# A change to a kernel

A Trainium2 kernel in raw Bass for eight cores. Each change is traced through the code before it is run; then its result is given, and at the end why.

## The inputs

From the reference program:

~~~python
D_MODEL = 1024
BATCH = 1
SEQ = 2048
DEPTH = 1
MIX_WIDTH = D_MODEL
ATTN_WIDTH = MIX_WIDTH // 2
POOL_WIDTH = MIX_WIDTH - ATTN_WIDTH
DIFF_HEADS = 4
DIFF_HEAD_DIM = ATTN_WIDTH // (2 * DIFF_HEADS)
DIFF_V_DIM = 2 * DIFF_HEAD_DIM
POOL_WINDOWS = (2, 4, 8, 16)
POOL_GROUPS = len(POOL_WINDOWS)
POOL_GROUP_DIM = POOL_WIDTH // POOL_GROUPS
MEM_LEN = 256
CROSS_HEADS = 4
CROSS_HEAD_DIM = D_MODEL // CROSS_HEADS
D_FF = 4 * D_MODEL
ROPE_THETA = 10000.0
EPS = 1e-6
Q_BLOCK = 128
NEG_INF = -1e30
IN_COLS = 3 * ATTN_WIDTH + POOL_WIDTH
kernel_name = 'hymba_diffattn_pool_crossmem_layer'
_drawn_inputs = setup_inputs
def setup_inputs(seed: int = 0) -> dict:
    key = jax.random.key(seed)
    ks = jax.random.split(key, 24)
    L, D = DEPTH, D_MODEL
    return {
        'x': jax.random.normal(ks[0], (BATCH, SEQ, D), jnp.float32),
        'mem': jax.random.normal(ks[1], (BATCH, MEM_LEN, D), jnp.float32),
        'norm_mix_pre': _gain(ks[2], (L, D)),
        'w_in': _nrm(ks[3], (L, D, IN_COLS), D),
        'lambda_q1': 0.1 * jax.random.normal(ks[4], (L, DIFF_HEAD_DIM), jnp.float32),
        'lambda_k1': 0.1 * jax.random.normal(ks[5], (L, DIFF_HEAD_DIM), jnp.float32),
        'lambda_q2': 0.1 * jax.random.normal(ks[6], (L, DIFF_HEAD_DIM), jnp.float32),
        'lambda_k2': 0.1 * jax.random.normal(ks[7], (L, DIFF_HEAD_DIM), jnp.float32),
        'subln_gain': _gain(ks[8], (L, DIFF_V_DIM)),
        'pool_w': _nrm(ks[9], (L, POOL_GROUPS, POOL_GROUP_DIM, POOL_GROUP_DIM), POOL_GROUP_DIM),
        'pool_scale': 1.0 + 0.1 * jax.random.normal(ks[10], (L, POOL_WIDTH), jnp.float32),
        'w_out': _nrm(ks[11], (L, MIX_WIDTH, D), MIX_WIDTH),
        'norm_mix_post': _gain(ks[12], (L, D)),
        'norm_cross_pre': _gain(ks[13], (L, D)),
        'norm_mem': _gain(ks[14], (L, D)),
        'w_cq': _nrm(ks[15], (L, D, D), D),
        'w_ckv': _nrm(ks[16], (L, D, 2 * D), D),
        'w_co': _nrm(ks[17], (L, D, D), D),
        'norm_cross_post': _gain(ks[18], (L, D)),
        'norm_mlp_pre': _gain(ks[19], (L, D)),
        'w_up': _nrm(ks[20], (L, D, D_FF), D),
        'w_down': _nrm(ks[21], (L, D_FF, D), D_FF),
        'norm_mlp_post': _gain(ks[22], (L, D)),
    }
def setup_inputs(seed=0):
    import zlib
    import numpy as np
    out = dict(_drawn_inputs(seed))
    spreads = {}
    factors = {'lambda_k1': 3.617,
     'lambda_q2': 3.838,
     'subln_gain': 5.472,
     'norm_mix_post': 3.946,
     'norm_cross_pre': 4.543,
     'norm_mem': 3.268,
     'norm_cross_post': 47.537,
     'norm_mlp_pre': 56.551,
     'norm_mlp_post': 85.33}
    for name, (base, spread) in spreads.items():
        noise = np.random.default_rng([zlib.crc32(name.encode()), seed]).standard_normal(out[name].shape)
        drawn = base * np.exp(spread * noise) if base else spread * noise
        out[name] = __import__('jax').numpy.asarray(drawn.astype(out[name].dtype))
    for name, factor in factors.items():
        out[name] = (out[name] * factor).astype(out[name].dtype)
    return out
~~~

## The kernel

This version passes the check below. Parts that the changes do not touch are left out, as marked.

~~~python
from contextlib import ExitStack
import math
import numpy as np
import concourse.bass as bass
from concourse import mybir
F32 = mybir.dt.float32
F32R = mybir.dt.float32r
ALU = mybir.AluOpType
ACT = mybir.ActivationFunctionType
AX = mybir.AxisListType
CORES = 8
P = 128
D = 1024
S = 2048
KD = D // P
TILES = S // P
X_HALVES = (slice(0, KD // 2), slice(KD // 2, KD))
HEADS = 4
HD = 64
# ... lines 20 to 27 left out
CH = 4
CHD = D // CH
MEM = 256
MT = MEM // P
# ... lines 32 to 34 left out
BANK = 512
TOK = 2 * P
UNIT = 2048
W_K, W_V, W_Q, W_U = range(4)
Q_AFTER, U_AFTER = 2, 3
ROTATIONS = [("k", t) for t in range(Q_AFTER + 1)] + [("q", 0), ("q", 1)] + [("k", t) for t in range(Q_AFTER + 1, TILES)]
ROTATION = {what: n for n, what in enumerate(ROTATIONS)}
MIX_ORDER = (2, 3, 0, 1)
FFU = FF // 256
STEPS = ([("ck", h) for h in range(CH)] + [("mix", n) for n in MIX_ORDER] + [("cv", 0), ("cv", 1)]
         + [("cq", h) for h in range(CH)] + [("cv", 2), ("cv", 3)] + [("co", n) for n in range(KD // 2)] + [("up", 0)]
         + [s for i in range(1, FFU) for s in (("up", i), ("down", i - 1))] + [("down", FFU - 1)])
# ... lines 47 to 53 stand in the diff
    return sum(raw_slot(i) == raw_slot(j) for i in range(j + 1))
# ... lines 55 to 75 stand in the diff
def chunk_before(at):
    return max((n for n in range(at) if CHUNK_BANK[n] == CHUNK_BANK[at]), default=None)
def combines_after(h, r, n):
    return h + 1 if r == 0 else HEADS + 2 * h + n // 2 + 1
# ... lines 80 to 92 left out
SQUARES = (KEY_ROWS[:Q_AFTER + 1] + [("own", n) for n in range(3)] + KEY_ROWS[Q_AFTER + 1:]
           + [(norm, r) for norm in ("mix_z", "mix_x", "co_z", "co_x", "mlp_z") for r in range(2)])
STAT = {what: n for n, what in enumerate(SQUARES)}
STATS = len(SQUARES)
NORM_STAT = STAT["mix_z", 0]
def product(pe, out, w_hi, w_lo, x_hi, x_lo, start, stop):
    pe.matmul(out, w_hi, x_lo, start=start, stop=False)
    pe.matmul(out, w_hi, x_hi, start=False, stop=False)
    return pe.matmul(out, w_lo, x_hi, start=False, stop=stop)
# ... lines 102 to 109 left out
def f32(ap):
    return ap.bitcast(F32)
def build(nc, a, out):
    with ExitStack() as stack:
        def sb(name, shape, dtype=F32):
# ... lines 115 to 118 left out
        first = (nc.sbuf_base + 31) // 32 * 32
        KEYS, VALUES, WORK, SIDE = (first + 4 * sum(sizes[:n]) for n in range(4))
        sb("regions", [P, sum(sizes)])
        def place(name, region, at, *shape, dtype=F32):
            return shaped(nc.alloc_sbuf_tensor_at(name, [P, int(np.prod(shape))], dtype, offset=region + 4 * at)[:, :], shape)
        def w_place(part, what, k):
            at = {"hi": 0, "lo": BANK}[part]
# ... lines 126 to 128 left out
        w_hi, w_lo = ([[w_place(part, what, k) for k in range(KD)] for what in range(4)] for part in ("hi", "lo"))
# ... lines 130 to 134 left out
        own_rows = place("own_rows", SIDE, 7680, 3, D)
        kst = place("kst", KEYS, 0, COMPS, TILES, P, dtype=F32R)
# ... lines 137 to 144 stand in the diff
        q1 = [place(f"q1_{r}", SIDE, 7680 + 2048 * r, 2, HEADS, P, dtype=F32R) for r in range(2)]
        q2 = [place(f"q2_{r}", SIDE, 8704 + 2048 * r, 2, HEADS, P, dtype=F32R) for r in range(2)]
# ... lines 147 to 158 left out
        d_hi = in_keys("d_hi", 4, 0, GROUPS, TOK, dtype=F32R)
        d_lo = in_keys("d_lo", 5, 0, GROUPS, TOK, dtype=F32R)
# ... lines 161 to 183 stand in the diff
        ckT_hi = place("ckT_hi", KEYS, 0, KD, MEM, dtype=F32R)
        ckT_lo = place("ckT_lo", KEYS, 2048, KD, MEM, dtype=F32R)
        cv_hi = place("cv_hi", KEYS, 4096, MT, D, dtype=F32R)
        cv_lo = place("cv_lo", KEYS, 6144, MT, D, dtype=F32R)
        at = sb("attention_small", [P, 256])
# ... lines 189 to 217 left out
        cos = [tables[:, HD * b:HD * (b + 1)] for b in range(2)]
        sin = [tables[:, HD * (2 + b):HD * (3 + b)] for b in range(2)]
        ident = sb("ident", [P, P])
        ones = sb("ones", [P, P])
        sub_gain = sb("sub_gain", [P, VD])
        gain_mix_pre = sb("gain_mix_pre", [P, KD])
        gain_mem = sb("gain_mem", [P, KD])
# ... lines 225 to 233 left out
        rstd = sb("rstd", [P, STATS])
# ... lines 235 to 239 left out
        ps = stack.enter_context(nc.psum_tensor("banks", [P, 8, BANK], F32))
# ... lines 241 to 249 left out
        ms_done, eps_done, rstd_done = sem("ms_done"), sem("eps_done"), sem("rstd_done")
        q_mm, u_mm, k_mm, v_mm = sem("q_mm"), sem("u_mm"), sem("k_mm"), sem("v_mm")
        diag_done, spread_mm, spread_copied = sem("diag_done"), sem("spread_mm"), sem("spread_copied")
        rope_step, rope_done = sem("rope_step"), sem("rope_done")
        qT_mm, q_hi_done, q_lo_done = sem("qT_mm"), sem("q_hi_done"), sem("q_lo_done")
        kT_mm, k_hi_done, k_lo_done = sem("kT_mm"), sem("k_hi_done"), sem("k_lo_done")
        x_raw_in, x_raw_1_in, x_row_in = sem("x_raw_in"), sem("x_raw_1_in"), sem("x_row_in")
        tables_in = [sem(f"tables_in{b}") for b in range(2)]
        x_hi_done, x_lo_done, v_copied = sem("x_hi_done"), sem("x_lo_done"), sem("v_copied")
# ... lines 259 to 262 left out
        mask_in, memT_in = sem("mask_in"), sem("memT_in")
        m_normed, mT_hi_done, mT_lo_done = sem("m_normed"), sem("mT_hi_done"), sem("mT_lo_done")
        scores_mm, chunk_maxed, shift_done, exp_done = (sem("scores_mm"), sem("chunk_maxed"), sem("shift_done"),
                                                        sem("exp_done"))
        factor_step, combined = sem("factor_step"), sem("combined")
        aT_mm, aT_copied, value_mm = sem("aT_mm"), sem("aT_copied"), sem("value_mm")
        o_copied, o_sq_done, o_mean_step, o_rstd_done, o_normed = (
            sem("o_copied"), sem("o_sq_done"), sem("o_mean_step"), sem("o_rstd_done"), sem("o_normed"))
        oT_mm, oT_hi_done, oT_lo_done = sem("oT_mm"), sem("oT_hi_done"), sem("oT_lo_done")
        raw_in = [sem(f"raw_in{s}") for s in range(RAWS + 1)]
        ring_hi_done, ring_lo_done, step_mm, half_mm = (sem("ring_hi_done"), sem("ring_lo_done"), sem("step_mm"),
                                                        sem("half_mm"))
        ck_hi_done, ck_lo_done = sem("ck_hi_done"), sem("ck_lo_done")
# ... lines 276 to 292 left out
        U_BANK = (3, 4, 5, 6)
# ... lines 294 to 300 stand in the diff
        TALL_BANK = {"ck": (2, 2, 2, 2), "cv": (6, 7, 4, 5), "cq": (4, 5, 6, 7), "up": (0, 1, 6, 7)}
# ... lines 302 to 316 left out
        def raw_rows(t):
            return x_raw_1 if t == 1 else x_raw
# ... lines 319 to 321 left out
        with nc.Block() as block:
            @block.sync
            def _(sp):
# ... lines 325 to 388 left out
                sp.wait_ge(x_lo_done, 2 * TILES)
# ... lines 390 to 403 stand in the diff
                for j in range(5):
                    unit_load(j)
                sp.wait_ge(scores_mm, TOTAL_CHUNKS)
# ... lines 407 to 426 left out
            def _(pool):
# ... lines 428 to 430 left out
                def inverse_rms(n, rows=P):
# ... lines 432 to 436 left out
                    pool.tensor_tensor(rstd[:rows, col], mean_eps[:rows, col], minus_half[:rows, 0:1], ALU.pow
                                       ).then_inc(rstd_done, 1)
                for n in range(NORM_STAT):
                    inverse_rms(n, 2 * HALO if n == STAT["own", 2] else P)
# ... lines 441 to 452 stand in the diff
                    pool.wait_ge(o_mean_step, 2 + 2 * h + 2)
# ... lines 454 to 478 left out
            def _(act):
# ... lines 480 to 491 left out
                def own_split(n):
                    ks = slice(2 * n, 2 * n + 2)
# ... lines 494 to 498 left out
                def row_square(what):
                    act.wait_ge(x_row_in, 16 * (KEY_ROWS.index(what) + 1))
                    square(STAT[what], x_row, x_row)
                def x_split(t):
                    if t == 1:
# ... lines 504 to 513 stand in the diff
                    for c in range(2):
# ... lines 515 to 519 left out
                def k_high(t):
                    act.wait_ge(kT_mm, t + 1)
                    for c in range(2):
                        part = slice(c * HD, (c + 1) * HD)
                        done = act.activation(kst[part, c:COMPS:2, t], by_block(ps[part, 2]), ACT.Copy)
                    done.then_inc(k_hi_done, 1)
                def value_copy(step):
                    n = VS[step]
                    act.wait_ge(aT_mm, n + 1)
                    if n >= 2:
                        act.wait_ge(value_mm, n - 1)
                    act.activation(aT(step), by_block(ps[:, AT_BANK]), ACT.Copy).then_inc(aT_copied, 1)
                def exps(row):
                    h, r, c = row
                    i = ROW[row]
                    act.wait_ge(shift_done, i + 1)
                    if c == 0 and h >= 2:
# ... lines 537 to 546 stand in the diff
                        bank = CHUNK_BANK[first_chunk(i) + n]
# ... lines 548 to 553 stand in the diff
                    act.activation(o_junk, o_n[:, r, h * VD:(h + 1) * VD], ACT.Square, accum_out=o_sq[:, r, h:h + 1]
                                   ).then_inc(o_sq_done, 1)
                def gap(t, what):
                    row, moved, _ = gap_after(t, what)
                    if moved:
                        value_copy(moved)
                    if row:
                        exps(row)
                def o_copy(h):
                    act.wait_ge(value_mm, VS[h, 1, 3] + 1)
                    act.activation(o_n[:, 1, h * VD:(h + 1) * VD], ps[:, O_BANK, :VD], ACT.Copy).then_inc(o_copied, 1)
                    act.wait_ge(o_copied, h + 2)
                    o_squares(1, h)
                def tall_high(kind, n, dst, done, scale=1.0):
                    act.wait_ge(step_mm, AT[kind, n] + 1)
# ... lines 569 to 582 stand in the diff
                act.wait_ge(const_done, 1)
                act.activation(minus_half[:], ones[:, :HEADS], ACT.Copy, scale=-0.5).then_inc(const_done, 1)
# ... lines 585 to 587 left out
                x_split(1)
# ... lines 589 to 607 stand in the diff
                        act.activation(own_rstd_b, ps[:, SPREAD_BANK, :OWN], ACT.Copy).then_inc(spread_copied, 1)
# ... lines 609 to 626 left out
                    if t == 6:
                        act.wait_ge(pooled_step, 3)
                        act.activation(d_hi, pooled.rearrange("p g r n -> p g (r n)"), ACT.Copy).then_inc(d_hi_done, 1)
                    if t == 7:
                        act.wait_ge(y_mm, 1)
                        for g in range(GROUPS):
                            done = act.activation(y_hi[:, g], ps[:, 6 + g // 2, g % 2 * TOK:(g % 2 + 1) * TOK],
# ... lines 634 to 656 stand in the diff
                    if late_keys(t - 1):
# ... lines 658 to 688 stand in the diff
                        o_copy(HEADS - 1)
# ... lines 690 to 783 left out
            def _(dve):
# ... lines 785 to 789 left out
                def own_low(n):
                    ks = slice(2 * n, 2 * n + 2)
                    dve.wait_ge(own_hi_done, n + 1)
                    dve.tensor_tensor(own_lo[:, ks], own_raw[:, ks], f32(own_hi[:, ks]), ALU.subtract
                                      ).then_inc(own_lo_done, 1)
# ... lines 795 to 801 stand in the diff
                    scale, half = rstd[:, stat:stat + 1], HD // 2
                    dve.wait_ge(rstd_done, stat + 1)
# ... lines 804 to 819 left out
                def q_low(r):
                    dve.wait_ge(q_hi_done, r + 1)
                    dve.wait_ge(q2_zeroed, 2)
                    for c in range(2):
                        part = slice(c * HD, (c + 1) * HD)
                        done = dve.scalar_tensor_tensor(q2[r][part, c], by_block(ps[part, Q_BANK[r]]), HD ** -0.5,
                                                        f32(q1[r][part, c]), ALU.mult, ALU.subtract)
                    done.then_inc(q_lo_done, 1)
                def k_low(t):
                    dve.wait_ge(k_hi_done, t + 1)
                    for c in range(2):
                        part, other = slice(c * HD, (c + 1) * HD), slice((1 - c) * HD, (2 - c) * HD)
                        done = dve.tensor_tensor(kst[other, c:COMPS:2, t], by_block(ps[part, 2]),
                                                 f32(kst[part, c:COMPS:2, t]), ALU.subtract)
                    done.then_inc(k_lo_done, 1)
# ... lines 835 to 864 left out
                def diagonal(target, stat, rows=P):
                    dve.wait_ge(rstd_done, stat + 1)
                    dve.tensor_scalar(target, ident[:rows, :rows], rstd[:rows, stat:stat + 1], None, ALU.mult
                                      ).then_inc(diag_done, 1)
# ... lines 869 to 887 left out
                def combine(h, r):
                    at = 3 * (HEADS * r + h)
# ... lines 890 to 894 left out
                    dve.wait_ge(factor_step, at + 2)
                    dve.tensor_scalar(factor[:, r, h:h + 1], inverse[:, r, h:h + 1], sums[:, r, h, 0:1], minus_lam[:],
                                      ALU.mult, ALU.mult).then_inc(factor_step, 1)
                    dve.wait_ge(factor_step, at + 3)
                    for n in range(0, CHUNKS[r], 2):
# ... lines 900 to 905 stand in the diff
                        row_max(row)
                    if what == W_K and t > FIRST_GAP and not late_keys(t - 1):
                        k_low(t - 1)
                    if row and row[2] == 1:
                        combine(row[0], 0)
                def normed(n):
                    return (0, slice(0, HEADS), 0) if n == 1 else (1, slice(n - 2, n - 1), n - 1)
                def o_mean_square(r, heads, at):
                    l0 = sums[:, r, heads, 0]
                    dve.scalar_tensor_tensor(o_eps[:, r, heads], l0, EPS, l0, ALU.mult, ALU.mult).then_inc(o_mean_step, 1)
                    dve.wait_ge(o_mean_step, 2 * at + 1)
                    dve.wait_ge(o_sq_done, HEADS * r + heads.stop)
                    dve.scalar_tensor_tensor(o_mean[:, r, heads], o_sq[:, r, heads], 1.0 / VD, o_eps[:, r, heads],
                                             ALU.mult, ALU.add).then_inc(o_mean_step, 1)
                def o_gain(r, heads, at):
                    dve.wait_ge(o_rstd_done, at + 1)
                    for h in range(heads.start, heads.stop):
                        mine = o_n[:, r, h * VD:(h + 1) * VD]
                        done = dve.scalar_tensor_tensor(mine, mine, o_rstd[:, r, h:h + 1], sub_gain[:], ALU.mult, ALU.mult)
                    done.then_inc(o_normed, 1)
                dve.wait_ge(gain_in, 16)
                x_low(0)
                w_low(W_K, range(KD // 2))
# ... lines 929 to 935 stand in the diff
                        w_low(W_U)
                        dve.wait_ge(small_in, 16 * 7)
                        dve.wait_ge(q_mm, KD)
                        for r in range(2):
                            rotate(ROTATION["q", r], Q_BANK[r], STAT["own", r], own_cos[:, r], own_sin[:, r])
# ... lines 941 to 956 stand in the diff
                        for n in range(4):
# ... lines 958 to 977 left out
                    if t == 7:
                        dve.wait_ge(y_hi_done, 1)
                        for g in range(GROUPS):
                            done = dve.scalar_tensor_tensor(
# ... lines 982 to 986 left out
                    gap(t, W_K)
# ... lines 988 to 1007 stand in the diff
                                      ).then_inc(ring_lo_done, 1)
                def tall_low(kind, n, dst, hi, hi_done, done, scale=1.0):
                    dve.wait_ge(hi_done, n + 1)
                    dve.scalar_tensor_tensor(dst, tall_bank(kind, n).rearrange("p (d s) -> p d s", d=2), scale, f32(hi),
# ... lines 1012 to 1032 stand in the diff
                    o_gain(*normed(n))
                    low(n + 1)
# ... lines 1035 to 1040 left out
                def add_normed(r, nth, kind, norm, gain, z, scale=1.0, between=None):
                    stat = STAT[norm, r]
# ... lines 1043 to 1146 left out
            def _(pe):
                def project(t, what, bank, done, ks=range(KD)):
                    for k in ks:
                        if what == W_K and k % (KD // 2) == 0:
# ... lines 1151 to 1163 stand in the diff
                        pe.wait_ge(w_lo_done, KD * W_Q + k + 1)
                        for r in range(2):
# ... lines 1166 to 1191 left out
                def k_transpose(t):
                    pe.wait_ge(rope_done, ROTATION["k", t] + 1)
                    if t:
                        pe.wait_ge(k_lo_done, t)
                    else:
                        pe.wait_ge(small_in, 16 * 7)
                    transpose_rotated(2, rotated[ROTATION["k", t] % 2]).then_inc(kT_mm, 1)
                def scores(row, ns=None):
                    h, r, c = row
                    i = ROW[row]
                    for n in ns or range(CHUNKS[r]):
                        at = first_chunk(i) + n
                        bank, before = CHUNK_BANK[at], chunk_before(at)
                        if before is not None:
# ... lines 1206 to 1211 stand in the diff
                def transpose(step):
                    h, r, n = step
                    s = VS[step]
                    pe.wait_ge(combined, combines_after(h, r, n))
# ... lines 1216 to 1230 left out
                def gap(t, what):
                    row, moved, used = gap_after(t, what)
                    if used:
                        values(used)
                    if row:
                        scores(row)
                    if moved:
                        transpose(moved)
                pe.wait_ge(const_done, 1)
                for _ in range(WARM_UP):
                    pe.matmul(ps[:, SPREAD_BANK, :P], ones[:], ones[:], start=True, stop=True)
# ... lines 1242 to 1248 stand in the diff
                        for r in range(2):
                            n = ROTATION["q", r]
                            pe.wait_ge(rope_done, n + 1)
# ... lines 1252 to 1277 stand in the diff
                        k_transpose(0)
# ... lines 1279 to 1289 left out
                    if t == FIRST_GAP:
                        pe.wait_ge(k_lo_done, FIRST_GAP)
# ... lines 1292 to 1297 stand in the diff
                def tall(kind, n, x_hi, x_lo, amid={}):
                    hi, lo = unit(AT[kind, n], KD)
                    for i in range(2):
                        cols = slice(i * P, (i + 1) * P)
                        for k in range(KD):
                            if (i, k) in amid:
                                amid[i, k]()
                            last = product(pe, tall_bank(kind, n)[:, i * TOK:(i + 1) * TOK], hi[:, k, cols], lo[:, k, cols],
                                           x_hi[:, k], x_lo[:, k], start=(k == 0), stop=(k == KD - 1))
                    last.then_inc(step_mm, 1)
# ... lines 1308 to 1328 left out
                def transpose_rows(norm, r, count_unit=False):
                    for _, bank, ks in xt_groups(norm, r):
                        pe.wait_ge(x_new, 4 * norm + 2 * r + ks[-1] // 4 + 1)
                        for i, k in enumerate(ks):
                            last = pe.transpose(ps[:, bank, i * P:(i + 1) * P], x_own[:, r, k * P:(k + 1) * P], ident[:])
                            if count_unit and k == 0:
                                last.then_inc(step_mm, 1)
                        last.then_inc(xT_mm, 1)
                def differences(h, ns):
                    for n in ns:
                        step = (h, 1, n)
# ... lines 1340 to 1363 stand in the diff
                wide("mix", MIX_ORDER[0], y_hi, y_lo, MIX_ORDER[0] % 2 * 2, True)
                pe.wait_ge(o_normed, HEADS + 1)
                pe.wait_ge(ck_lo_done, CH)
# ... lines 1367 to 1496 left out
    cos, sin = rope_tables()
# ... lines 1498 to 1534 left out
~~~

## The check

Each version is built for the chip and then run in the instruction-level simulator with its race detector on. The run must end, and the outputs must be finite and agree with the reference within bounds. A version can fail by a data race, a semaphore race, a deadlock, NaN or inf, wrong values, a read of memory that it has not written, or a refusal by the build. The simulator fills memory that was never written with NaN and refuses most reads of bytes that still belong to an earlier tile.

## Change 1, to the kernel above

~~~diff
--- before.py
+++ after.py
@@ -47,7 +47,8 @@
 AT = {step: s for s, step in enumerate(STEPS)}
 RING = 4
 RAWS = 3
-EARLY_RAWS = (3, 0, 1, 0, 1)
+EARLY_RAWS = (2, 3, 2, 3, 2, 3)
+KEY_SLOT = RING + 1
 def raw_slot(j):
     return EARLY_RAWS[j] if j < len(EARLY_RAWS) else j % RAWS
 def raw_uses(j):
@@ -55,21 +56,23 @@
 def ring_slot(j):
     if j >= AT["up", 0]:
         return (j - AT["up", 0] - 1) % (RING + 1)
-    return 2 + j % 2 if j < CH else j % RING
+    if j < CH:
+        return 3 if j % 2 else KEY_SLOT
+    return j % RING
 ROWS = [(h, r, c) for r in range(2) for h in range(HEADS) for c in range(2)]
 ROW = {row: i for i, row in enumerate(ROWS)}
 CHUNKS = (2, 4)
 A_CHUNKS = 2 * HEADS * CHUNKS[0]
 TOTAL_CHUNKS = A_CHUNKS + 2 * HEADS * CHUNKS[1]
 AT_BANK, O_BANK = 6, 7
-A_BANKS, FIRST_BANKS, B_BANKS = (3, 4, 5), (3, 4, 5, 0, AT_BANK, O_BANK, 1, 3), (4, 5, 0, 1, 3)
+A_BANKS, FIRST_BANKS, B_BANKS = (3, 4, 5), (5, 0, 3, 4, AT_BANK, 2, 5, 0), (4, 1, 3, 5, 0)
 CHUNK_BANK = ([A_BANKS[n % len(A_BANKS)] for n in range(A_CHUNKS)] + list(FIRST_BANKS)
               + [B_BANKS[n % len(B_BANKS)] for n in range(TOTAL_CHUNKS - A_CHUNKS - len(FIRST_BANKS))])
 VALUE_STEPS = [(h, r, n) for r in range(2) for h in range(HEADS) for n in range(CHUNKS[r])]
 VS = {step: n for n, step in enumerate(VALUE_STEPS)}
 A_STEPS = VS[0, 1, 0]
 WARM_UP = 14
-LAST_VALUES = 5
+TAIL = TILES - 3
 FIRST_GAP = 8
 def first_chunk(i):
     return sum(CHUNKS[r] for _, r, _ in ROWS[:i])
@@ -137,8 +140,9 @@
         v_all = place("v_all", VALUES, 0, TILES, AW)
         x_raw = place("x_raw", SIDE, 0, KD, P)
         x_raw_1 = place("x_raw_1", VALUES, 0, KD, P)
-        x_hi = [place(f"x_hi{b}", SIDE, 2048 + 2048 * b, KD, P, dtype=F32R) for b in range(2)]
-        x_lo = [place(f"x_lo{b}", SIDE, 3072 + 2048 * b, KD, P, dtype=F32R) for b in range(2)]
+        x_at = (2048, 4096, 7680)
+        x_hi = [place(f"x_hi{b}", SIDE, at, KD, P, dtype=F32R) for b, at in enumerate(x_at)]
+        x_lo = [place(f"x_lo{b}", SIDE, at + 1024, KD, P, dtype=F32R) for b, at in enumerate(x_at)]
         x_row = place("x_row", SIDE, 1024, D)
         rotated = [place(f"rotated{b}", SIDE, 6144 + BANK * b, COMPS, HD) for b in range(2)]
         rope_b = place("rope_b", SIDE, 7168, COMPS, HD)
@@ -161,23 +165,23 @@
         pw_raw = in_keys("pw_raw", 6, 0, GROUPS, P)
         pw_hi = in_keys("pw_hi", 6, BANK, GROUPS, P, dtype=F32R)
         pw_lo = in_keys("pw_lo", 7, 0, GROUPS, P, dtype=F32R)
-        mem_diag = place("mem_diag", SIDE, 7680, 2, P)
-        mem_rstd_b = place("mem_rstd_b", SIDE, 7936, MEM)
+        mem_diag = place("mem_diag", WORK, 6144, 2, P)
+        mem_rstd_b = place("mem_rstd_b", WORK, 6400, MEM)
         o_n = place("o_n", SIDE, 8192, 2, AW)
         o_junk = place("o_junk", SIDE, 9216, VD)
         keys_tail = place("keys_tail", KEYS, 0, COMPS, S)[:, :, S - BANK:]
         e0_a = [keys_tail[:, 2 * b:2 * b + 2] for b in range(2)]
         e1_a = keys_tail[:, 4:6]
         aT_a = [by_block(keys_tail[:, 6 + s]) for s in range(2)]
-        e0_b = [place(f"e0_b{b}", SIDE, 4096 * (1 - b), 4, BANK) for b in range(2)]
-        e1_b = place("e1_b", SIDE, 2048, 4, BANK)
+        e0_b = [place(f"e0_b{b}", region, 0, 4, BANK) for b, region in enumerate((WORK, SIDE))]
+        e1_b = place("e1_b", WORK, 2048, 4, BANK)
         aT_b = [place(f"aT_b{s}", SIDE, 6144 + BANK * s, 4, P) for s in range(2)]
         mem_raw = place("mem_raw", SIDE, 0, KD, MEM)
         mT_hi = place("mT_hi", WORK, 4096, KD, MEM, dtype=F32R)
         mT_lo = place("mT_lo", WORK, 6144, KD, MEM, dtype=F32R)
         raws = [place(f"raws{s}", *at, UNIT) for s, at in
                 enumerate(((WORK, 8192), (WORK, 10240), (SIDE, 4096), (SIDE, 2048)))]
-        ring_place = ((KEYS, 8192), (KEYS, 12288), (WORK, 0), (WORK, 12288), (WORK, 4096))
+        ring_place = ((KEYS, 8192), (KEYS, 12288), (WORK, 0), (WORK, 12288), (WORK, 4096), (WORK, 8192))
         ring_hi = [place(f"ring_hi{s}", region, at, UNIT, dtype=F32R) for s, (region, at) in enumerate(ring_place)]
         ring_lo = [place(f"ring_lo{s}", region, at + UNIT, UNIT, dtype=F32R)
                    for s, (region, at) in enumerate(ring_place)]
@@ -294,7 +298,9 @@
         Q_BANK = (6, 7)
         SPREAD_BANK = 7
         def k_bank(t):
-            return 5 if t == 1 else 0
+            return {1: 5, TILES - 2: 3, TILES - 1: 4}.get(t, 0)
+        def x_buffer(t):
+            return 2 if t == TILES - 1 else t % 2
         def v_bank(t):
             return 4 if t == 1 else 1
         WIDE_BANK = {"mix": (0, 4), "co": (6, 0), "down": (2, 4)}
@@ -390,14 +396,12 @@
                 sp.wait_ge(ms_done, NORM_STAT)
                 sp.dma_start(mem_raw, a["memT"]).then_inc(memT_in, 16)
                 def unit_load(j):
-                    if j == 0:
-                        sp.wait_ge(v_mm, TILES - 1)
-                    elif j <= 2:
-                        sp.wait_ge(v_mm, TILES)
-                    elif j <= 4:
+                    if j <= 1:
+                        sp.wait_ge(v_mm, TILES - 2 + j)
+                    elif j <= 5:
                         sp.wait_ge(ring_lo_done, j - 1)
-                    elif j == 5:
-                        sp.wait_ge(aT_mm, VS[2, 1, 3] + 1)
+                    elif j <= 7:
+                        sp.wait_ge(step_mm, CH - 1)
                     else:
                         sp.wait_ge(ring_lo_done, j - RAWS + 1)
                     sp.dma_start(raws[raw_slot(j)], a["stream"][j]).then_inc(raw_in[raw_slot(j)], 16)
@@ -441,12 +445,6 @@
                     if n == STAT["own", 2]:
                         for r in range(2):
                             pool.memset(f32(q2[r]), 0.0).then_inc(q2_zeroed, 1)
-                pool.wait_ge(mT_hi_done, 1)
-                pool.tensor_tensor(mT_lo[:, :KD // 2], mem_raw[:, :KD // 2], f32(mT_hi[:, :KD // 2]), ALU.subtract
-                                   ).then_inc(mT_lo_done, 1)
-                pool.wait_ge(ring_hi_done, 1)
-                pool.tensor_tensor(ring_lo[ring_slot(0)], raws[raw_slot(0)], f32(ring_hi[ring_slot(0)]), ALU.subtract
-                                   ).then_inc(ring_lo_done, 1)
                 pool.wait_ge(o_mean_step, 2)
                 pool.tensor_tensor(o_rstd[:, 0], o_mean[:, 0], minus_half[:], ALU.pow).then_inc(o_rstd_done, 1)
                 for h in range(HEADS):
@@ -504,10 +502,12 @@
                         act.wait_ge(x_raw_1_in, 16)
                     else:
                         act.wait_ge(x_raw_in, 16 * max(t, 1))
-                    if t >= 2:
+                    if t == TILES - 1:
+                        act.wait_ge(scores_mm, A_CHUNKS)
+                    elif t >= 2:
                         act.wait_ge(v_mm, t - 1)
                     for ks in X_HALVES:
-                        act.activation(x_hi[t % 2][:, ks], raw_rows(t)[:, ks], ACT.Copy).then_inc(x_hi_done, 1)
+                        act.activation(x_hi[x_buffer(t)][:, ks], raw_rows(t)[:, ks], ACT.Copy).then_inc(x_hi_done, 1)
                 def q_high(r):
                     act.wait_ge(qT_mm, r + 1)
                     act.wait_ge(ms_done, STAT["own", 2] + 1)
@@ -537,10 +537,8 @@
                         act.wait_ge(aT_mm, VS[h - 2, r, CHUNKS[r] - 1] + 1)
                     if c == 1 and h:
                         act.wait_ge(combined, combines_after(h - 1, r, CHUNKS[r] - 1))
-                    if (h, r, c) == (0, 1, 0):
-                        act.wait_ge(v_mm, TILES)
-                    if (h, r, c) == (0, 1, 1):
-                        act.wait_ge(ring_lo_done, 1)
+                    if (h, r) == (0, 1):
+                        act.wait_ge(k_mm, TILES)
                     if (h, r, c) == (1, 1, 0):
                         act.wait_ge(mT_lo_done, 2)
                     for n in range(CHUNKS[r]):
@@ -548,6 +546,16 @@
                         act.activation((e0(h, r) if c == 0 else e1(r))[:, n], ps[:, bank], ACT.Exp,
                                        bias=minus_max[:, i:i + 1], accum_out=part_sum[:, 2 * h + r, c, n:n + 1]
                                        ).then_inc(exp_done, 1)
+                def v_copy(t):
+                    act.wait_ge(v_mm, t + 1)
+                    stat = STAT["key", t]
+                    act.wait_ge(rstd_done, stat + 1)
+                    act.activation(v_all[:, t], ps[:, v_bank(t)], ACT.Copy, scale=rstd[:, stat:stat + 1]).then_inc(v_copied, 1)
+                def m_high(n):
+                    ks = slice(n * 4, n * 4 + 4)
+                    act.wait_ge(m_normed, n * 4 + 4)
+                    act.wait_ge(k_mm, TILES)
+                    act.activation(mT_hi[:, ks], mem_raw[:, ks], ACT.Copy).then_inc(mT_hi_done, 1)
                 def o_squares(r, h):
                     if r or h:
                         act.wait_ge(o_sq_done, HEADS * r + h)
@@ -569,14 +577,15 @@
                     act.activation(dst, tall_bank(kind, n), ACT.Copy, scale=scale).then_inc(done, 1)
                 def split(j):
                     act.wait_ge(raw_in[raw_slot(j)], 16 * raw_uses(j))
-                    if j == 0:
-                        act.wait_ge(k_mm, TILES)
-                    elif j == 1:
+                    if j <= 1:
                         act.wait_ge(v_mm, TILES)
                     elif j < CH:
                         act.wait_ge(step_mm, j - 1)
                     elif j < CH + 2:
                         act.wait_ge(scores_mm, first_chunk(ROW[j - 2, 1, 1] + 1))
+                    elif j == CH + 2:
+                        act.wait_ge(combined, combines_after(HEADS - 1, 1, 3))
+                        act.wait_ge(aT_mm, VS[2, 1, 3] + 1)
                     else:
                         act.wait_ge(step_mm, j - RING + (j < AT["up", 0]))
                     act.activation(ring_hi[ring_slot(j)], raws[raw_slot(j)], ACT.Copy).then_inc(ring_hi_done, 1)
@@ -589,19 +598,19 @@
                 w_split(W_K, range(KD // 2, KD))
                 row_square(("key", 0))
                 w_split(W_V)
-                for t in range(TILES):
+                for t in range(TAIL):
                     if t == Q_AFTER:
                         w_split(W_Q)
                         row_square(("key", t))
                     if t == U_AFTER:
                         w_split(W_U)
                         row_square(("key", t))
-                    if 1 <= t < TILES - 1:
+                    if 1 <= t:
                         x_split(t + 1)
                     if t == Q_AFTER + 1:
                         for r in range(2):
                             q_high(r)
-                    if Q_AFTER < t < TILES - 1:
+                    if Q_AFTER < t:
                         row_square(("key", t + 1))
                     if t == U_AFTER + 1:
                         act.wait_ge(spread_mm, 1)
@@ -634,23 +643,7 @@
                                                   ACT.Copy, scale=pool_scale[:, g:g + 1])
                         done.then_inc(y_hi_done, 1)
                     gap(t, W_K)
-                    if t == TILES - 2:
-                        act.wait_ge(spread_mm, 2)
-                        act.activation(mem_rstd_b, ps[:, AT_BANK, :MEM], ACT.Copy).then_inc(spread_copied, 1)
-                    if t == TILES - 1:
-                        act.wait_ge(k_mm, TILES)
-                        for n in range(2):
-                            ks = slice(n * 4, n * 4 + 4)
-                            act.wait_ge(m_normed, n * 4 + 4)
-                            act.activation(mT_hi[:, ks], mem_raw[:, ks], ACT.Copy).then_inc(mT_hi_done, 1)
-                            if n == 0:
-                                k_high(t - 1)
-                        split(0)
-                        k_high(t)
-                    act.wait_ge(v_mm, t + 1)
-                    stat = STAT["key", t]
-                    act.wait_ge(rstd_done, stat + 1)
-                    act.activation(v_all[:, t], ps[:, v_bank(t)], ACT.Copy, scale=rstd[:, stat:stat + 1]).then_inc(v_copied, 1)
+                    v_copy(t)
                     if t == 0:
                         row_square(("key", 1))
                     gap(t, W_V)
@@ -658,31 +651,48 @@
                         k_high(t - 1)
                     if ("mem", t + 1 - MEM_AFTER) in STAT:
                         row_square(("mem", t + 1 - MEM_AFTER))
-                    if t == TILES - 2:
-                        act.wait_ge(value_mm, A_STEPS)
-                        act.activation(o_n[:, 0], ps[:, O_BANK], ACT.Copy).then_inc(o_copied, 1)
+                x_split(TILES - 2)
+                row_square(("key", TILES - 2))
+                gap(TAIL, W_K)
+                x_split(TILES - 1)
+                row_square(("key", TILES - 1))
+                k_high(TILES - 4)
+                k_high(TILES - 3)
+                k_high(TILES - 2)
+                act.wait_ge(spread_mm, 2)
+                act.activation(mem_rstd_b, ps[:, AT_BANK, :MEM], ACT.Copy).then_inc(spread_copied, 1)
+                v_copy(TILES - 3)
+                k_high(TILES - 1)
+                m_high(0)
+                exps((0, 1, 0))
+                v_copy(TILES - 2)
+                m_high(1)
+                exps((0, 1, 1))
+                v_copy(TILES - 1)
+                act.wait_ge(value_mm, A_STEPS)
+                act.activation(o_n[:, 0], ps[:, O_BANK], ACT.Copy).then_inc(o_copied, 1)
+                split(0)
+                for h in range(1, HEADS + 1):
+                    if h == HEADS:
+                        split(HEADS)
+                        tall_high("ck", h - 1, ckT_hi[:, 2 * h - 2:2 * h], ck_hi_done)
+                    value_copy((h - 1, 1, 0))
+                    if h >= 2:
+                        o_copy(h - 2)
+                    value_copy((h - 1, 1, 1))
+                    if h == 1:
                         act.wait_ge(o_copied, 1)
                         for head in range(HEADS):
                             o_squares(0, head)
-                for h in range(HEADS + 1):
-                    if h:
-                        value_copy((h - 1, 1, 0))
-                        if h >= 2:
-                            o_copy(h - 2)
-                        value_copy((h - 1, 1, 1))
                     if h < HEADS:
                         exps((h, 1, 0))
-                        if h:
-                            split(h + 1)
                         exps((h, 1, 1))
-                        if h == 0:
-                            split(1)
-                        if h == 0:
+                        split(h)
+                        if h == 1:
                             act.wait_ge(scores_mm, first_chunk(ROW[0, 1, 1] + 1))
-                        tall_high("ck", h, ckT_hi[:, 2 * h:2 * h + 2], ck_hi_done)
-                    if h:
-                        value_copy((h - 1, 1, 2))
-                        value_copy((h - 1, 1, 3))
+                        tall_high("ck", h - 1, ckT_hi[:, 2 * h - 2:2 * h], ck_hi_done)
+                    value_copy((h - 1, 1, 2))
+                    value_copy((h - 1, 1, 3))
                 for j in range(HEADS + 1, HEADS + 4):
                     split(j)
                     if j == HEADS + 1:
@@ -795,7 +805,7 @@
                 def x_low(t):
                     for n, ks in enumerate(X_HALVES):
                         dve.wait_ge(x_hi_done, 2 * t + n + 1)
-                        dve.tensor_tensor(x_lo[t % 2][:, ks], raw_rows(t)[:, ks], f32(x_hi[t % 2][:, ks]), ALU.subtract
+                        dve.tensor_tensor(x_lo[x_buffer(t)][:, ks], raw_rows(t)[:, ks], f32(x_hi[x_buffer(t)][:, ks]), ALU.subtract
                                           ).then_inc(x_lo_done, 1)
                 def rotate(n, bank, stat, cos_t, sin_t):
                     source = ps[:, bank].rearrange("p (c d) -> p c d", d=HD)
@@ -900,6 +910,14 @@
                         mine = e0(h, r)[:, n:n + 2]
                         dve.scalar_tensor_tensor(mine, e1(r)[:, n:n + 2], factor[:, r, h:h + 1], mine,
                                                  ALU.mult, ALU.add).then_inc(combined, 1)
+                def rotate_key(t):
+                    dve.wait_ge(k_mm, t + 1)
+                    dve.wait_ge(tables_in[t % 2], 32 * (t // 2 + 1))
+                    rotate(ROTATION["k", t], k_bank(t), STAT["key", t], cos[t % 2], sin[t % 2])
+                def m_norm(ks):
+                    for k in ks:
+                        dve.scalar_tensor_tensor(mem_raw[:, k], mem_raw[:, k], gain_mem[:, k:k + 1], mem_rstd_b,
+                                                 ALU.mult, ALU.mult).then_inc(m_normed, 1)
                 def gap(t, what):
                     row, _, _ = gap_after(t, what)
                     if row:
@@ -929,7 +947,7 @@
                 x_low(1)
                 w_low(W_K, range(KD // 2, KD))
                 w_low(W_V)
-                for t in range(TILES):
+                for t in range(TAIL):
                     if t == Q_AFTER:
                         w_low(W_Q)
                     if t == U_AFTER:
@@ -941,16 +959,14 @@
                         diagonal(diag[:, 0], STAT["own", 0])
                         diagonal(diag[:, 1], STAT["own", 1])
                         diagonal(diag[:2 * HALO, 2, :2 * HALO], STAT["own", 2], 2 * HALO)
-                    if 1 <= t < TILES - 1:
+                    if 1 <= t:
                         x_low(t + 1)
                     if t == U_AFTER + 1:
                         u_scale()
                     if t == Q_AFTER + 1:
                         for r in range(2):
                             q_low(r)
-                    dve.wait_ge(k_mm, t + 1)
-                    dve.wait_ge(tables_in[t % 2], 32 * (t // 2 + 1))
-                    rotate(ROTATION["k", t], k_bank(t), STAT["key", t], cos[t % 2], sin[t % 2])
+                    rotate_key(t)
                     if 1 <= t <= FIRST_GAP:
                         k_low(t - 1)
                     if t == 1:
@@ -988,20 +1004,30 @@
                     gap(t, W_V)
                     if late_keys(t - 1):
                         k_low(t - 1)
-                    if t == TILES - 3:
-                        for n in range(MT):
-                            diagonal(mem_diag[:, n], STAT["mem", n])
-                    if t == TILES - 2:
-                        dve.wait_ge(memT_in, 16)
-                        dve.wait_ge(spread_copied, 2)
-                        for k in range(KD):
-                            dve.scalar_tensor_tensor(mem_raw[:, k], mem_raw[:, k], gain_mem[:, k:k + 1], mem_rstd_b,
-                                                     ALU.mult, ALU.mult).then_inc(m_normed, 1)
-                dve.wait_ge(mT_hi_done, 2)
-                dve.tensor_tensor(mT_lo[:, KD // 2:], mem_raw[:, KD // 2:], f32(mT_hi[:, KD // 2:]), ALU.subtract
-                                  ).then_inc(mT_lo_done, 1)
+                x_low(TILES - 2)
+                rotate_key(TILES - 3)
+                x_low(TILES - 1)
+                rotate_key(TILES - 2)
+                k_low(TILES - 4)
+                rotate_key(TILES - 1)
+                k_low(TILES - 3)
+                for n in range(MT):
+                    diagonal(mem_diag[:, n], STAT["mem", n])
                 row_max((0, 1, 0), range(2))
+                k_low(TILES - 2)
+                row_max((0, 1, 0), (2,))
+                dve.wait_ge(memT_in, 16)
+                dve.wait_ge(spread_copied, 2)
+                m_norm(range(KD // 2))
                 k_low(TILES - 1)
+                row_max((0, 1, 0), (3,))
+                m_norm(range(KD // 2, KD))
+                row_max((0, 1, 1))
+                for n in range(2):
+                    ks = slice(n * 4, n * 4 + 4)
+                    dve.wait_ge(mT_hi_done, n + 1)
+                    dve.tensor_tensor(mT_lo[:, ks], mem_raw[:, ks], f32(mT_hi[:, ks]), ALU.subtract).then_inc(mT_lo_done, 1)
+                combine(0, 1)
                 def low(j):
                     dve.wait_ge(ring_hi_done, j + 1)
                     dve.tensor_tensor(ring_lo[ring_slot(j)], raws[raw_slot(j)], f32(ring_hi[ring_slot(j)]), ALU.subtract
@@ -1012,21 +1038,16 @@
                                              ALU.mult, ALU.subtract).then_inc(done, 1)
                 def ck_low(h):
                     tall_low("ck", h, ckT_lo[:, 2 * h:2 * h + 2], ckT_hi[:, 2 * h:2 * h + 2], ck_hi_done, ck_lo_done)
-                for h in range(HEADS):
-                    row_max((h, 1, 0), {0: range(2, 4), 1: (3,)}.get(h))
-                    if h:
-                        ck_low(h - 1)
-                    if h == 1:
-                        low(1)
-                    if h:
-                        o_mean_square(*normed(h))
+                low(0)
+                for h in range(1, HEADS):
+                    row_max((h, 1, 0))
+                    o_mean_square(*normed(h))
                     row_max((h, 1, 1))
-                    if h:
-                        o_gain(*normed(h))
-                        low(h + 1)
-                    else:
-                        row_max((1, 1, 0), range(3))
+                    o_gain(*normed(h))
                     combine(h, 1)
+                    low(h)
+                    ck_low(h - 1)
+                low(HEADS)
                 ck_low(HEADS - 1)
                 for n in range(HEADS, HEADS + 2):
                     o_mean_square(*normed(n))
@@ -1151,13 +1172,20 @@
                             pe.wait_ge(x_lo_done, 2 * t + 2 * k // KD + 1)
                         if t == 0:
                             pe.wait_ge(w_lo_done, KD * what + k + 1)
-                        last = product(pe, ps[:, bank], x_hi[t % 2][:, k], x_lo[t % 2][:, k], w_hi[what][k], w_lo[what][k],
+                        last = product(pe, ps[:, bank], x_hi[x_buffer(t)][:, k], x_lo[x_buffer(t)][:, k], w_hi[what][k], w_lo[what][k],
                                        start=(k == 0), stop=(k == KD - 1))
                     if ks[-1] == KD - 1:
                         last.then_inc(done, 1)
                 def keys(t):
-                    pe.wait_ge(rope_done, ROTATION["k", t - 1 if t > 2 else 0] + 1)
+                    if t < TILES - 2:
+                        pe.wait_ge(rope_done, ROTATION["k", t - 1 if t > 2 else 0] + 1)
+                    else:
+                        pe.wait_ge(exp_done, A_CHUNKS)
                     project(t, W_K, k_bank(t), k_mm)
+                def vals(t, ks=range(KD)):
+                    if t > 1:
+                        pe.wait_ge(v_copied, t)
+                    project(t, W_V, v_bank(t), v_mm, ks)
                 def queries():
                     for k in range(KD):
                         pe.wait_ge(own_lo_done, k // 2 + 1)
@@ -1206,6 +1234,8 @@
                             pe.wait_ge(exp_done, before + 1)
                         if i == ROW[0, 1, 0]:
                             pe.wait_ge(k_lo_done, 4 * n + 4)
+                            if bank == k_bank(TILES - 2):
+                                pe.wait_ge(rope_done, ROTATION["k", TILES - 2] + 1)
                         keys = kst[:, 2 * h + c, 4 * n:4 * n + 4]
                         pe.matmul(ps[:, bank], q1[r][:, c, h], keys, start=True, stop=False)
                         pe.matmul(ps[:, bank], q2[r][:, c, h], keys, start=False, stop=True).then_inc(scores_mm, 1)
@@ -1242,7 +1272,7 @@
                 for ks in (range(KD // 2), range(KD // 2, KD)):
                     for t in range(2):
                         project(t, W_K, k_bank(t), k_mm, ks)
-                for t in range(TILES):
+                for t in range(TAIL):
                     if t > 1:
                         keys(t)
                     if t == Q_AFTER + 1:
@@ -1252,26 +1282,11 @@
                             transpose_rotated(Q_BANK[r], rotated[n % 2]).then_inc(qT_mm, 1)
                     elif t >= 2 and not late_keys(t - 1):
                         k_transpose(t - 1)
-                    if t == TILES - 2:
-                        pe.wait_ge(diag_done, 3 + MT)
-                        pe.wait_ge(aT_copied, A_STEPS)
-                        for n in range(MT):
-                            last = pe.matmul(ps[:, AT_BANK, n * P:(n + 1) * P], ones[:], mem_diag[:, n],
-                                             start=True, stop=True)
-                        last.then_inc(spread_mm, 1)
                     if t == FIRST_GAP:
                         pe.wait_ge(q_lo_done, 2)
                         pe.wait_ge(y_lo_done, 1)
                     gap(t, W_K)
-                    if t > 1:
-                        pe.wait_ge(v_copied, t)
-                    if t < TILES - 1:
-                        project(t, W_V, v_bank(t), v_mm)
-                    else:
-                        scores((0, 1, 0), range(3))
-                        project(t, W_V, v_bank(t), v_mm, range(KD - LAST_VALUES))
-                        k_transpose(t)
-                        project(t, W_V, v_bank(t), v_mm, range(KD - LAST_VALUES, KD))
+                    vals(t)
                     if t == Q_AFTER:
                         queries()
                     if t == 1:
@@ -1292,6 +1307,32 @@
                     gap(t, W_V)
                     if late_keys(t - 1):
                         k_transpose(t - 1)
+                first, second = range(KD // 2), range(KD // 2, KD)
+                keys(TILES - 3)
+                gap(TAIL, W_K)
+                keys(TILES - 2)
+                gap(TAIL, W_V)
+                k_transpose(TILES - 4)
+                keys(TILES - 1)
+                k_transpose(TILES - 3)
+                vals(TILES - 3, first)
+                k_transpose(TILES - 2)
+                pe.wait_ge(diag_done, 3 + MT)
+                pe.wait_ge(aT_copied, A_STEPS)
+                for n in range(MT):
+                    last = pe.matmul(ps[:, AT_BANK, n * P:(n + 1) * P], ones[:], mem_diag[:, n], start=True, stop=True)
+                last.then_inc(spread_mm, 1)
+                scores((0, 1, 0), range(3))
+                vals(TILES - 3, second)
+                k_transpose(TILES - 1)
+                vals(TILES - 2, first)
+                scores((0, 1, 0), (3,))
+                pe.wait_ge(spread_copied, 2)
+                pe.wait_ge(k_lo_done, TILES)
+                scores((0, 1, 1), range(2))
+                vals(TILES - 2, second)
+                scores((0, 1, 1), range(2, 4))
+                vals(TILES - 1)
                 def unit(s, blocks):
                     pe.wait_ge(ring_lo_done, s + 1)
                     return (w.rearrange("p (k n) -> p k n", k=blocks) for w in (ring_hi[ring_slot(s)], ring_lo[ring_slot(s)]))
@@ -1340,24 +1381,23 @@
                         transpose(step)
                         if VS[step] > A_STEPS:
                             values(VALUE_STEPS[VS[step] - 1])
-                pe.wait_ge(rope_done, len(ROTATIONS))
-                pe.wait_ge(spread_copied, 2)
-                pe.wait_ge(o_copied, 1)
-                scores((0, 1, 0), (3,))
-                scores((0, 1, 1), range(2))
                 pe.wait_ge(v_copied, TILES)
-                scores((0, 1, 1), (2,))
                 pe.wait_ge(mT_lo_done, 2)
-                pe.wait_ge(k_lo_done, TILES)
-                tall("ck", 0, mT_hi, mT_lo, {(0, KD // 2): lambda: scores((0, 1, 1), (3,)),
-                                             (1, 0): lambda: scores((1, 1, 0), range(3))})
                 for h in range(1, HEADS):
-                    scores((h, 1, 0), (3,) if h == 1 else None)
-                    differences(h - 1, (0, 1))
-                    scores((h, 1, 1))
-                    pe.wait_ge(ck_lo_done, h)
-                    tall("ck", h, mT_hi, mT_lo)
+                    scores((h, 1, 0))
+                    differences(h - 1, (0,))
+                    if h == 1:
+                        scores((h, 1, 1), (0,))
+                    differences(h - 1, (1,))
+                    scores((h, 1, 1), (1, 2, 3) if h == 1 else None)
+                    if h == 1:
+                        pe.wait_ge(exp_done, first_chunk(ROW[0, 1, 1] + 1))
+                    else:
+                        pe.wait_ge(ck_lo_done, h - 1)
+                    tall("ck", h - 1, mT_hi, mT_lo)
                     differences(h - 1, (2, 3))
+                pe.wait_ge(ck_lo_done, HEADS - 1)
+                tall("ck", HEADS - 1, mT_hi, mT_lo)
                 differences(HEADS - 1, range(CHUNKS[1]))
                 values(VALUE_STEPS[-1])
                 pe.wait_ge(exp_done, TOTAL_CHUNKS)
~~~

### Trace

1. Hunks in order.
- `EARLY_RAWS`, `KEY_SLOT`, `ring_slot`: units 0 to 5 land in raws 2/3; units 0 and 2 split into ring slot 5, units 1 and 3 into slot 3.
- `FIRST_BANKS`, `B_BANKS`, `k_bank`, `x_buffer`: banks and a third x buffer at SIDE 7680.
- Placements: mem_diag and mem_rstd_b to WORK 6144/6400, e0_b[0] to WORK 0, e1_b to WORK 2048, ring slot 5 at WORK 8192.
- SP: unit_load waits. Pool: two subtractions removed.
- ACT, DVE, PE: loops stop at `TAIL` = 13, hand-written tails follow, and the head loops shift by one.

2. Who owns WORK? Old unit 0 was split into WORK 0..4096 after k_mm 16. Old mT_hi and mT_lo used 4096..8192 after k_mm 16, while 8192..16384 waited for v_mm 16. This fits W_K in the lower half and W_V in the upper; w_place is left out. e0_b[0] and e1_b are written under `act.wait_ge(k_mm, TILES)`. mem_diag follows rotate_key(15), which waits for k_mm 16, and mem_rstd_b follows spread_mm 2. Slot 5 follows v_mm 16. These writes start late enough.

3. Does mT_lo destroy mem_diag or mem_rstd_b early? mT_lo[:, :4] covers WORK 6144..7168. PE finished mem_diag before spread_mm 2, and DVE waits for spread_copied 2. All eight m_norm reads are issued on DVE before the mT_lo writes, with row_max((0,1,1)) between them. The only remaining overlap is a write after a read on DVE, and row_max((0,1,1)) waits there for `chunk_maxed` counts that DVE compute raises after the m_norm reads.

4. x buffers: tile 13 uses SIDE 4096, 14 uses 2048, 15 uses 7680..9728. The last covers q1[0] and q2[0]. `act.wait_ge(scores_mm, A_CHUNKS)` means all 16 r=0 chunks have read them; q1[1] starts at 9728. o_n (8192..9216) and o_junk overlap too, but the o_n copy follows v_copy(15), hence v_mm 16. Unit 0 to SIDE 4096 waits for v_mm 14 and unit 1 to SIDE 2048 for v_mm 15; both tiles' K products are earlier on PE.

5. Does k_high(12) overwrite A data? keys_tail is kst tiles 12..15, holding e0_a, e1_a and aT_a. PE runs gap(13, W_V) before k_transpose(12), and ACT waits for kT_mm 13. The TensorE page of the Trainium skill says matmuls complete in program order, so the values matmuls are finished. gap_after is left out. ACT calls only gap(13, W_K) and DVE neither, which needs the last row by gap 12 and the last move by (13, W_K). Eight rows from the W_V gap of tile 8 at two gaps per tile end at the W_K gap of tile 12, which is compatible.

6. Tail, for a cycle.
- PE keys(13) needs x_lo 28 and rope 12. keys(14) needs exp_done 16 and x_lo 30. k_transpose(12) needs k_lo_done 12. keys(15) needs x_lo 32.
- DVE does x_low(14), rotate 13, x_low(15), rotate 14, k_low(12), rotate 15, k_low(13). ACT supplies splits 14 and 15, then k_high 12, 13, 14.
- k_transpose(13) needs k_low(12), available before rotate 15, which may itself need that transpose. k_transpose(14) needs k_low(13), available. Diagonals then precede the spread, and ACT copies it.
- vals(13) finishes, ACT v_copy(13) gives v_copied 14, and k_transpose(15) needs k_lo_done 15 = k_low(14). k_high(15) follows, then k_low(15) after the first four m_norm.
No circle appears. The body of rotate is partly hidden.

7. First B chunks: 16..19 use banks 5, 0, 3, 4; 20..23 use 6, 2, 5, 0. Bank 0 held K13: k_transpose(13) already waited for its rope. Bank 3 has the explicit rope wait for 14. Bank 4's chunk follows k_transpose(15), so rope 15. Bank 6 waits for spread_copied 2, bank 2 for k_lo_done 16. Chunk 22 waits for exp_done 17 and chunk 23 for exp_done 18. ACT runs exps((0,1,0)) before v_copy(14), and its last max needs only scores chunk 3, issued earlier. vals(15) needs v_copied 15, whose v_copy(14) needs vals(14, second), before chunks 22 and 23. Open V accumulation stays in bank 1, which none of these touches, so no first_mm clears it (the PSUM page of the Trainium skill).

8. Later chunks: 24.. use 4, 1, 3, 5, 0. Chunk 25 is the first in bank 1, covered by `pe.wait_ge(v_copied, TILES)`. The others have an exp_done wait through chunk_before. tall ck 0 in bank 2 waits for exp_done 24, covering chunk 21; ck 1, 2, 3 wait for ck_lo_done 1, 2, 3. The removed o_copied wait guarded a score in bank 7, absent now. The first B values need an aT copy issued on ACT after the o_n copy; the body of values is left out.

9. Head 1 by hand. ACT: split(0), value_copy(0,1,0), value_copy(0,1,1), squares, exps(1,1,0), exps(1,1,1), split(1), tall_high(ck 0). PE transposes steps 8 and 9 before chunk 29, which needs exp_done 25. Chunks 24..28 need at most exp_done 24, already reached. DVE low(0) meets split(0), row_max(1,1,0) releases exps, and o_mean_square meets o_sq_done 4. combine(1,1), low(1), ck_low(0) follow. PE's tall ck 0 needs ring_lo_done 1. In head 2, values for step 12 follow transpose 13, while ACT o_copy(0) needs value_mm 12, given by values(11) earlier. In head 3 o_sq_done 6 comes from o_copy(1). At the end split(4), low(4), tall ck 3 and ck_low(3) have no back edge.

10. Slot reuse. split(2) waits for step_mm 1 (unit 0 consumed), split(3) for 2. Raw loads 2..5 wait for ring_lo_done 1..4, each naming the prior user. Loads 6 and 7 into WORK 8192/10240 wait for step_mm 3, so units 0 and 2 of slot 5 are consumed. Unit 6 is split into WORK 0..4096: `combines_after(HEADS - 1, 1, 3)` ends e1_b use, aT_mm of (2,1,3) ends e0_b[0]. split(7) waits for step_mm 4, unit 3's. Units 4 and 5 cover key components 4,5 and 6,7 after their last scores. Load 8 waits for ring_lo_done 6, past unit 4. raw_uses recounts slots itself.

11. mem_raw and e0_b[1] both sit at SIDE 0: exps((1,1,0)) waits for mT_lo_done 2, and both increments now come from DVE. ckT_hi over key components 0 and 1 waits for scores_mm 24. Pool keeps no wait on removed work. The row_max split (0..1), (2,), (3,) depends on a hidden body, but the passing code already used partial lists ending in (3,). MEM_AFTER is hidden: mem squares must fall by tile 12. A later tenant of SIDE 2048 beside raw unit 5 is also hidden.

12. No printed line breaks. The riskiest access is x tile 15 written over q1[0]/q2[0] and later replaced by o_n, closed by `act.wait_ge(scores_mm, A_CHUNKS)` and v_copy(15)'s v_mm wait. Residual risk is a race or deadlock through hidden lines. The forecast is a pass.

Verdict before the run: it passes the check (chance of passing: 80 in 100).

### Result

The version passed the check. It also gave the right result on a Trainium2 chip.

## Why change 1 passed

A near version deadlocked:

~~~text
DeadlockException: Deadlock detected!
simulate(): machine quiescent with 35 timeline(s) still parked — deadlock:
  core 0 I-1044: parked on SemWait { wait: SyncWait { sync_type: semaphore, id: 176, ant_name: Some("aT_mm"), wait_mode: sem_ge_imm, wait_value: Some(10), wait_reg: None }, receive_overhead_ns: 4 }
  core 0 I-2093: parked on SemWait { wait: SyncWait { sync_type: semaphore, id: 180, ant_name: Some("o_sq_done"), wait_mode: sem_ge_imm, wait_value: Some(4), wait_reg: None }, receive_overhead_ns: 7 }
[cut]
~~~

From that version to this one:

~~~diff
--- before.py
+++ after.py
@@ -1386,8 +1386,10 @@
                 for h in range(1, HEADS):
                     scores((h, 1, 0))
-                    differences(h - 1, (0,) if h == 1 else (0, 1))
-                    scores((h, 1, 1))
+                    differences(h - 1, (0,))
                     if h == 1:
-                        differences(0, (1,))
+                        scores((h, 1, 1), (0,))
+                    differences(h - 1, (1,))
+                    scores((h, 1, 1), (1, 2, 3) if h == 1 else None)
+                    if h == 1:
                         pe.wait_ge(exp_done, first_chunk(ROW[0, 1, 1] + 1))
                     else:
~~~

The easiest place to break was PE's order for head 1. From `FIRST_BANKS` and `B_BANKS`, chunks 24 to 31 use banks 4, 1, 3, 5, 0, 4, 1, 3. Chunk 28 reuses bank 0 after chunk 23 and needs `exp_done` 24, which head 0's exponentials give. Chunk 29 reuses bank 4 after chunk 24 and needs `exp_done` 25, the first exponential of row (1, 1, 0).

ACT issues that exponential only after `value_copy((h - 1, 1, 1))`, which for h = 1 is step 9 and waits for `aT_mm` 10. PE raises `aT_mm` to 10 in `differences(h - 1, (1,))`. Of row (1, 1, 1), the passing order puts only `scores((h, 1, 1), (0,))`, chunk 28, in front of it, and chunks 29 to 31 behind it.

The near version issued all of `scores((h, 1, 1))` before `differences(0, (1,))`. PE then could not pass chunk 29, whose wait for `exp_done` 25 stands in front of the transpose that ACT needs before it can give that count. The message prints the wait for `aT_mm` 10, which matches ACT's step 9 copy. It also prints `o_sq_done` 4, which matches DVE's `o_mean_square(*normed(1))`: the four r = 0 squares stand behind that copy on ACT. PE's wait is not in the printed part of the message. The rule is from the code: a bank is rewritten only after its earlier chunk's exponential, and each engine takes its waits in program order.

The trace in hindsight. The forecast was right. Step 9 decided it: it puts transposes 8 and 9 before chunk 29, which needs `exp_done` 25, exactly the order the near version broke. Step 12 ranked another access, the third x buffer, as the riskiest.

Step 11 is false in "ckT_hi over key components 0 and 1": `ckT_hi` fills KEYS 0 to 2048, component 0 alone, and `ckT_lo` fills component 1. The wait for `scores_mm` 24 still covers both.

Step 2 rested on the left-out `w_place`, step 5 on `gap_after`, step 8 on `values`, and steps 6 and 11 on hidden bodies. The simulator's pass settles those doubts for the check; the separate chip run gave the right result.

To carry over. When scores for a later row are moved ahead of a transpose on PE, find for each chunk the earlier chunk in its bank, and check that the exponential it waits for does not itself stand on ACT behind a copy of that same transpose.
